# A change to a kernel

A Trainium2 kernel in raw Bass. Each change is traced through the code before it is run; then its result is given, and at the end why.

## The inputs

From the reference program:

~~~python
D_MODEL = 1024
BATCH = 1
SEQ = 512
DEPTH = 1
N_META = 16
BLOCK = 128
MLA_HEADS = 8
QK_NOPE = 64
QK_ROPE = 32
V_HEAD = 64
Q_LORA = 256
KV_LORA = 128
ROPE_THETA = 10000.0
MLA_WIDTH = MLA_HEADS * V_HEAD
CONV_CH = 512
CONV_K = 31
CONV_WIDTH = CONV_CH
MIX_WIDTH = MLA_WIDTH + CONV_WIDTH
IN_COLS = 2 * CONV_CH + Q_LORA + KV_LORA + QK_ROPE
N_KEYS = 128
N_EXPERTS = N_KEYS * N_KEYS
PEER_HEADS = 8
PEER_DK = 128
PEER_DK_HALF = PEER_DK // 2
PEER_TOPK = 16
PEER_CHUNK = 128
NORM_EPS = 1e-6
N_HEADS = 16
HEAD_DIM = 64
ATTN_WIDTH = N_HEADS * HEAD_DIM
KV_LATENT = 128
IDX_HEADS = 8
IDX_DIM = 64
TOPK_MAX = 256
Q_BLOCK = 128
RNN_WIDTH = 1024
RNN_BLOCKS = 16
RNN_BLOCK_DIM = RNN_WIDTH // RNN_BLOCKS
CONV_WIDTH_2 = 4
LRU_C = 8.0
SPLITS = (ATTN_WIDTH, KV_LATENT, IDX_HEADS * IDX_DIM, IDX_DIM, IDX_HEADS, ATTN_WIDTH, RNN_WIDTH, RNN_WIDTH, 2 * D_MODEL)
IN_WIDTH = sum(SPLITS)
_drawn_inputs = setup_inputs
def setup_inputs(seed=0):
    out = dict(first_inputs(seed))
    for name, value in second_inputs(seed + 1).items():
        if name != "x":
            out[name + "_2"] = value
    return out
def setup_inputs(seed=0):
    import zlib
    import numpy as np
    out = dict(_drawn_inputs(seed))
    spreads = {}
    factors = {'g_q': 3.404,
     'g_conv_ln': 2.803,
     'b_conv_ln': 3.157,
     'g_out_attn': 3.22,
     'g_out_conv': 3.092,
     'g_ffn_norm': 5.393,
     'norm_gain_2': 3.874,
     'b_merge_2': 28.15,
     'kv_norm_gain_2': 8.0,
     'idx_ln_gain_2': 5.772,
     'idx_ln_bias_2': 6.702,
     'conv_b_2': 7.345,
     'b_rg_a_2': 64.0,
     'b_rg_x_2': 64.0,
     'final_norm_gain_2': 31.141}
    for name, (base, spread) in spreads.items():
        noise = np.random.default_rng([zlib.crc32(name.encode()), seed]).standard_normal(out[name].shape)
        drawn = base * np.exp(spread * noise) if base else spread * noise
        out[name] = __import__('jax').numpy.asarray(drawn.astype(out[name].dtype))
    for name, factor in factors.items():
        out[name] = (out[name] * factor).astype(out[name].dtype)
    return out
~~~

## The kernel

This version passes the check below. Parts that the changes do not touch are left out, as marked.

~~~python
from contextlib import ExitStack
import numpy as np
import concourse.bass as bass
from concourse import mybir
F32 = mybir.dt.float32
F32R = mybir.dt.float32r
BF16 = mybir.dt.bfloat16
U32 = mybir.dt.uint32
ALU = mybir.AluOpType
ACT = mybir.ActivationFunctionType
AX = mybir.AxisListType
D = 1024
META = 16
S = 512
T = META + S
KT = D // 128
# ... lines 17 to 31 left out
SPILLED = 9
# ... lines 33 to 37 left out
FETCH = 128
# ... lines 39 to 46 left out
SC = 1.0 / (96.0 ** 0.5)
W_IN, W_OUT, W_Q, W_SPILL, W_EXP = 0, 12, 20, 28, 28 + 8 * SPILLED
# ... lines 49 to 84 left out
class Signal:
    def __init__(self, sem, step=1):
        self.sem, self.step = sem, step
        self.count, self.counts, self.planned = 0, {}, False
    def tell(self, *events):
        self.count += self.step
        for event in events:
            self.counts[event] = self.count
        return self.sem, self.step
    def at(self, *event):
        event = event[0] if len(event) == 1 else event
        return self.sem, self.counts[event] if self.planned else 1
class Plan:
    def step(self, *args, **kwargs):
        return self
    wait_ge = then_inc = dma_start = matmul = transpose = activation = copy = mul = sqrt = memset = step
    tensor_tensor = tensor_scalar = scalar_tensor_tensor = tensor_tensor_scan = tensor_reduce = step
    tensor_copy = reciprocal = max = max_index = match_replace = indirect_dma_start = step
def build_program(nc, hT, wstream, gains, consts, trig, w_uq, w_ukv, keys, w_uk, w_uv, w_rg, u_rows, v_rows, out):
    gdram = nc.dram_tensor("g_scratch", (128, BLOCKS, 128, 32), F32, kind="Internal").ap()
    adram = nc.dram_tensor("a_scratch", (128, SPILLED * 8, REST), F32, kind="Internal").ap()
    ctx = ExitStack()
    signals = []
    def signal(name, step=1):
        s = Signal(ctx.enter_context(nc.semaphore(name)), step)
        signals.append(s)
        return s
    def sb(stack, name, shape, dt=F32):
        return stack.enter_context(nc.sbuf_tensor(name, shape, dt))
    banks = [ctx.enter_context(nc.psum_tensor(f"bank{i}", [128, 512], F32)) for i in range(4)]
    wide = [ctx.enter_context(nc.psum_tensor(f"wide{i}", [128, 1024], F32)) for i in range(2)]
    h = sb(ctx, "h", [128, KT, T])
    X = ExitStack()
# ... lines 118 to 124 stand in the diff
    wl = [sb(ctx, f"wl{i}", [128, 1024], F32R) for i in range(NSPLIT)]
    gn = sb(ctx, "gn", [128, NG])
    cst = sb(ctx, "cst", [128, 1024])
# ... lines 128 to 147 left out
    A = ExitStack()
    trg = sb(A, "trg", [128, T])
    uq = sb(A, "uq", [128, 2048])
    ukv = sb(A, "ukv", [128, 1024])
    cq = sb(A, "cq", [128, 3, T])
    cqn = sb(A, "cqn", [128, 3, T])
    kr = sb(A, "kr", [128, T])
    hc = sb(A, "hc", [128, 4, PADC + T])
    vt = sb(A, "vt", [128, 5, 512])
    kTh = [sb(A, f"kTh{i}", [128, T]) for i in range(2)]
    qTh = [sb(A, f"qTh{i}", [128, 512]) for i in range(2)]
    Pb = [sb(A, f"P{i}", [128, T]) for i in range(4)]
    PTb = [sb(A, f"PT{i}", [128, 640]) for i in range(3)]
    mx = [sb(A, f"mx{i}", [128, 4]) for i in range(6)]
    attn = sb(A, "attn", [128, 4, 512])
    co = sb(A, "co", [128, 4, 512])
# ... lines 164 to 170 stand in the diff
    iota_psum = wide[1][:, 0:128]
    eidx = diag[:, 0, :].bitcast(U32)
    egate, eact, eweight = diag[:, 1, :], diag[:, 2, :], diag[:, 3, :]
# ... lines 174 to 210 left out
    E = ExitStack()
    mixed = sb(E, "mixed", [128, 8, 512])
    ckvT = sb(E, "ckvT", [128, 512])
    ckv = sb(E, "ckv", [128, 4, 128])
    dt_ = [sb(E, f"dt{i}", [128, 128 * (i + 1)]) for i in range(1, 4)]
    uv = sb(E, "uv", [128, 16, 64])
    R = ExitStack()
# ... lines 218 to 220 left out
    rg = sb(R, "rg", [128, 2, 8, 128])
# ... lines 222 to 233 left out
    G = ExitStack()
    qT = sb(G, "qT", [128, 8, 512])
    qlr = [sb(G, f"ql{i}", [128, 512]) for i in range(2)]
    ga = sb(G, "ga", [128, 8, 512])
    ma = sb(G, "ma", [128, 8, 512])
    uk = sb(G, "uk", [128, 8, 128])
# ... lines 240 to 246 left out
    halves = [wide[i // 2][:, 512 * (i % 2):512 * (i % 2) + 512] for i in range(4)]
# ... lines 248 to 258 left out
    gemm = signal("gemm")
# ... lines 260 to 268 left out
    v_mm, v_made = signal("v_mm"), signal("v_made")
    qk_mm, qk_act, qk_dve = signal("qk_mm"), signal("qk_act"), signal("qk_dve")
    scored, row_max, softened, recip, normed = (signal(x) for x in ("scored", "row_max", "softened", "recip", "normed"))
    turned, turned_out, valued, out_scaled = (signal(x) for x in ("turned", "turned_out", "valued", "out_scaled"))
# ... lines 273 to 290 left out
    late_out = signal("late_out")
    lat_mm, lat_q, lat_p, lat_max, lat_soft = (signal(x) for x in ("lat_mm", "lat_q", "lat_p", "lat_max", "lat_soft"))
# ... lines 293 to 299 stand in the diff
    EXPERTS = list(expert_steps())
    U_STEPS = [(n, i) for what, n, i in EXPERTS if what == "U"]
    U_AT = {ni: j for j, ni in enumerate(U_STEPS)}
# ... lines 303 to 305 left out
    rb_oc = cqn[:, 0, :]
    PICKS = fetch_picks()
# ... lines 308 to 313 stand in the diff
    def on_vector(n):
        return n < 2 or W_EXP + 10 <= n < W_IDX and n % 2 == 1
# ... lines 316 to 323 left out
        at, taps = {}, []
# ... lines 325 to 341 left out
    def tensor(pe):
        tile = [0]
        bank_freed = {}
        def take(bank, *freed):
            for s, event in bank_freed.get(bank, ()):
                pe.wait_ge(*s.at(event))
            bank_freed[bank] = freed
# ... lines 349 to 355 left out
        def passes(o, s, xh, xl, a, b, x_ready, ks, shift, *told):
# ... lines 357 to 365 left out
            m.then_inc(*gemm.tell(*told))
# ... lines 367 to 376 left out
        def ones_sums(src, n, bank, col, first, name, rows=128, last=False):
            tts = token_tiles(n)
            for j, (a, m) in enumerate(tts):
                mm = pe.matmul(bank[0:m, col + j:col + j + 1], src[0:rows, a:a + m], ones[0:rows, 0:1],
                               start=first and j == 0, stop=last, skip_group_check=True)
            mm.then_inc(*sums.tell(name))
        def broadcast(name, n, bank):
            for j, (a, m) in enumerate(token_tiles(n)):
                pe.wait_ge(*spread.at(name, j))
                mm = pe.matmul(bank[:, a:a + m], ones[0:m, :], diag[0:m, j, 0:m], start=True, stop=True)
            mm.then_inc(*bcast.tell(name))
# ... lines 388 to 394 left out
        def first_products():
            bs = [[next_bank(("in", i, j), (z_out, ("in", i, j))) for j in range(2)] for i in range(2)]
            for i, k in [(0, 0)] + [(i, k + 1 - i) for k in range(KT - 1) for i in range(2)] + [(1, KT - 1)]:
# ... lines 398 to 405 left out
                for j, (a, b) in enumerate(CH):
# ... lines 407 to 410 left out
                    if k == KT - 1:
                        m.then_inc(*gemm.tell(("in", i, j), *([("tile", i)] if j else [])))
# ... lines 413 to 431 left out
        def project_q(hd, bank=banks[2], key=2):
            take(key, (qk_act, ("q", hd)), (qk_dve, ("qv", hd)))
            for k in range(2):
# ... lines 435 to 455 stand in the diff
                da, db = max(a, d0), min(b, cols)
                mm = pe.matmul(wb[:, da:db], identb[:, :], cmaskb[:, da - d0:db - d0], start=False, stop=True,
                               skip_group_check=True)
            mm.then_inc(*scored.tell(n))
        def turn(n):
            qt = UNITS[n][1]
            P = Pb[n % 4]
            pe.wait_ge(*normed.at(n))
            take(0, (turned_out, n))
            pe.transpose(wide[0][0:META, 640:768], P[:, 0:META], ident)
# ... lines 466 to 484 stand in the diff
                take("wide1", (latent_norm, 1))
                broadcast("q", T, wide[1])
            if c == 2:
                project_q(0, wide[0], "wide0")
                project_k(0, 0, wide[1], "wide1")
# ... lines 490 to 494 left out
            if c == 0:
                pe.wait_ge(*mean.at("kv", 1))
                take("wide0", (latent_norm, 2))
                broadcast("kv", T, wide[0])
            if c == 1:
                pe.wait_ge(*ld_uq.at("uq"))
                pe.wait_ge(*ld_ukv.at("ukv"))
# ... lines 502 to 510 stand in the diff
            for k in range(31):
                pe.wait_ge(*tap_w.at(k))
                pe.matmul(banks[1][:, :], cd[k % ND][:, :], hc[:, 3, k:k + 512], start=k == 0,
                          stop=k == 30).then_inc(*tap_mm.tell(k))
                yield
        def conv_norms(n):
            if n == 23:
# ... lines 518 to 520 left out
                for c in range(4):
                    mm = pe.matmul(banks[1][:, :], inv512[:, :], co[:, c, :], start=c == 0, stop=c == 3)
                mm.then_inc(*conv_mean.tell("mean"))
# ... lines 524 to 529 left out
            if n == 31:
                pe.wait_ge(*mean.at("ln", 0))
                broadcast("ln", 512, banks[1])
        conv_mms = conv_taps()
        for n in range(len(UNITS) + 4):
            if 1 < n < len(UNITS):
                scores(n)
            if n > 0:
# ... lines 538 to 553 stand in the diff
        def half_out(half, m, x_ready):
            n = W_OUT + 4 * half + m // 2
            if m % 2 == 0:
                pe.wait_ge(*w_hi.at(n))
                pe.wait_ge(*w_lo.at(n))
            bank = next_bank(("out", half, m), (h_added, ("out", 1, m)) if half else (out_scaled, m))
            passes(bank[:, :], n % NSPLIT, XH, XL, 0, 512, x_ready, range(4 * half, 4 * half + 4),
# ... lines 561 to 565 left out
        for m in range(8):
            half_out(0, m, attention_ready if m == 0 else None)
            if m == 0:
# ... lines 569 to 573 left out
                pe.wait_ge(*turned_out.at(31))
# ... lines 575 to 606 left out
        def route(tt):
            q0 = tt * 128
            for half in range(2):
# ... lines 610 to 618 left out
                for i in range(4):
                    hd = half * 4 + i
                    for p in range(2):
                        mm = pe.matmul(wide[0][:, p * 512 + i * 128:p * 512 + i * 128 + 128],
                                       qp[64 * p:64 * p + 64, hd, q0:q0 + 128], ky[64 * p:64 * p + 64, hd, :],
                                       start=True, stop=True, skip_group_check=True)
                mm.then_inc(*key_mm.tell((tt, half)))
# ... lines 626 to 633 left out
            for i in range(3):
                mm = pe.transpose(bank[:, i * 128:i * 128 + 128], ijg[:, i, :], ident)
            mm.then_inc(*ijg_mm.tell(tt))
        def scatter(t0):
            for q in range(t0 // 4, t0 // 4 + 2):
                bank = next_bank(("scat", q), (scat_out, q))
                for i in range(4):
                    pe.wait_ge(*hot_gate.at(4 * q + i))
                    mm = pe.matmul(bank[:, i * 128:i * 128 + 128], hots[q % 4][1][:, i, :], hots[q % 4][0][:, i, :],
# ... lines 643 to 654 left out
        for what, n, i in EXPERTS:
# ... lines 656 to 658 left out
            else:
                product(WTH[n % 2], WTL[n % 2], *weighted(("V", n, i), (h_added, ("V", n, i))),
                        x_ready=wt_ready(n) if i == 0 else None)
                if (n, i) == (N_GROUPS - 2, 6):
                    pe.wait_ge(*row_sum_out.at("sbuf"))
                    pe.wait_ge(*picked.at("u", 127))
                    for k in range(KT):
                        mm = pe.transpose(wide[0][:, k * 128:k * 128 + 128], xtok[:, k, :], ident)
# ... lines 667 to 681 left out
        bank = next_bank("wx", (idx_out, ("wx",)))
        pe.wait_ge(*idx_step.at("w"))
        for j in range(4):
            mm = pe.matmul(bank[:, j * 8:j * 8 + 8], tmp[0][64:96, j * 128:j * 128 + 128], ident[64:96, 64:72],
                           start=True, stop=True, skip_group_check=True)
        mm.then_inc(*idx_mm.tell("wx"))
        bank = next_bank("mean", (idx_step, "centred"))
# ... lines 689 to 691 left out
        pe.wait_ge(*scaled.at("two", 7))
# ... lines 693 to 700 left out
        def latent_keys():
# ... lines 702 to 710 left out
            for j in range(4):
                mm = pe.transpose(bank[:, j * 128:j * 128 + 128], ckvT[:, j * 128:j * 128 + 128], ident)
            mm.then_inc(*idx_mm.tell("ckv_t"))
# ... lines 714 to 717 left out
        for pair in range(4):
# ... lines 719 to 733 left out
        pe.wait_ge(*ld_rg.at("rg"))
# ... lines 735 to 748 left out
        for what in ("q", "ga", "ma"):
            for m in range(8):
                product(XH, XL, *full((what, m), (late_out, (what, m))))
# ... lines 752 to 766 stand in the diff
            if qt == 0:
# ... lines 768 to 774 stand in the diff
            pe.wait_ge(*lat_norm.at(n))
            if n > 1:
                pe.wait_ge(*lat_turned.at(n - 2))
            for i in range(qt + 1):
                mm = pe.transpose(TB[n % 2][:, i * 128:i * 128 + 128], eP[n % 6][:, i * 128:i * 128 + 128], ident)
            mm.then_inc(*lat_mm.tell(("t", n)))
        def values2(n):
# ... lines 782 to 786 left out
            for i in range(qt + 1):
                mm = pe.matmul(o, ckv[:, i, :], ePT[n % 3][:, i * 128:i * 128 + 128], start=i == 0, stop=i == qt,
                               skip_group_check=True)
            mm.then_inc(*lat_mm.tell(("v", n)))
        def out_head(hd):
# ... lines 792 to 797 stand in the diff
            pe.matmul(PAIR[b0:b0 + 64, :], uv[:, hd, :], tmp[hd % 2][:, 0:512], start=True, stop=True,
                      skip_group_check=True).then_inc(*lat_mm.tell(("o", hd)))
        latent_q(0)
        for n in range(len(UNITS2) + 7):
            if n < len(UNITS2):
# ... lines 803 to 810 stand in the diff
                out_head(UNITS2[n - 6][0] - 1)
                out_head(UNITS2[n - 6][0])
        bank_freed.update({0: [(lat_p, 62)], 1: [(lat_p, 63)], 2: [(lat_o, 15)], 3: [(lat_gated, 7)]})
# ... lines 814 to 854 left out
    def scalar(act):
        tile = [0]
        def split_hi(n):
# ... lines 858 to 860 left out
            if n >= NSPLIT:
                act.wait_ge(*gemm.at("tile", n - NSPLIT))
            act.copy(wh[n % NSPLIT][:, :], wraw[n % NRAW][:, :]).then_inc(*w_hi.tell(n))
# ... lines 864 to 874 left out
        def to_rb(name, n, bank):
            act.wait_ge(*bcast.at(name))
            act.copy((rb_oc if name == "oc" else rb)[:, 0:n], bank[:, 0:n]).then_inc(*rb_ready.tell(name))
# ... lines 878 to 901 left out
        act.copy(identb[:, :], ident).then_inc(*consts_made.tell("identb"))
        act.copy(cmaskb[:, :], cmask).then_inc(*consts_made.tell("cmaskb"))
        act.mul(inv512[:, :], ones, 1.0 / 512.0).then_inc(*consts_made.tell("inv512"))
        act.mul(inv64[:, :], ones, 1.0 / 64.0).then_inc(*consts_made.tell("inv64"))
# ... lines 906 to 919 left out
        def tap_weights(n):
            for k in range(weights[0], min(weights[0] + n, 31)):
                if k >= ND:
                    act.wait_ge(*tap_mm.at(k - ND))
                act.mul(cd[k % ND][:, :], ident, g("conv_w", 3 * 31 + k)).then_inc(*tap_w.tell(k))
                weights[0] += 1
        def conv_evict():
            act.wait_ge(*tap_mm.at(30))
# ... lines 928 to 942 stand in the diff
            if n > 3:
                act.wait_ge(*turned.at(n - 4))
            act.activation(Pb[n % 4][:, 0:cols], wide[n % 2][:, 0:cols], ACT.Exp, bias=mx[n % 6][:, 0:1],
                           accum_out=mx[n % 6][:, 1:2]).then_inc(*softened.tell(n))
# ... lines 947 to 956 stand in the diff
                tap_weights(2)
            stream()
            if c == 2:
                project_q(0, wide[0])
                project_k(0, 0, wide[1])
            for j, (a, b) in enumerate(CH):
                u = tmp[(2 * c + 1) % 3]
                act.wait_ge(*gate_in.at(("u", c, j)))
# ... lines 965 to 970 stand in the diff
            if c == 1:
                for i in range(5):
                    m = META if i == 0 else 128
                    act.wait_ge(*v_mm.at(i))
                    act.copy(vt[0:m, i, :], bank_of["v", i][0:m, :]).then_inc(*v_made.tell(i))
# ... lines 976 to 994 left out
        act.wait_ge(*gemm.at("tile", W_OUT - 1))
        for n in range(len(UNITS) + 4):
            if 0 <= n - 3 < len(UNITS):
                turn(n - 3)
            if n < len(UNITS):
# ... lines 1000 to 1010 stand in the diff
            if n - 4 in (7, 15, 23, 31):
                pair = (n - 4) // 8
                act.wait_ge(*valued.at(n - 4))
                scaled_hi(XH[:, pair, 0:512], banks[3][:, :], g("g_oa", pair), "oa", pair)
                if pair == 0:
                    act.wait_ge(*latent_norm.at(2))
                if pair > 1:
                    act.wait_ge(*added.at("oa", pair - 1))
# ... lines 1019 to 1030 left out
        for c in range(4):
            act.wait_ge(*scaled.at("oc", c))
            act.copy(XH[:, 4 + c, 0:512], co[:, c, :]).then_inc(*x_hi.tell(("oc", c)))
# ... lines 1034 to 1053 left out
        for k in range(KT):
            act.wait_ge(*scaled.at("ffn", k))
            act.copy(XH[:, k, FETCH:S], tmps[k % 5][:, FETCH:S]).then_inc(*x_hi.tell(("ffn", k)))
# ... lines 1057 to 1059 left out
        act.wait_ge(*gemm.at("out", 1, 7))
        act.copy(xtok, wide[0][:, :].rearrange("p (k d) -> p k d", k=KT)).then_inc(*xtok_out.tell("sbuf"))
        act.copy(iota_psum, iota).then_inc(*iota_out.tell("psum"))
# ... lines 1063 to 1109 left out
        for half in range(2):
# ... lines 1111 to 1187 left out
        act.copy(ckvT[:, :], bank_of[("ckv",)][:, :]).then_inc(*idx_out.tell(("ckv",)))
        for n, (j, qt) in enumerate(HEAD_PAIRS):
# ... lines 1190 to 1205 left out
        def branch_in(c):
            stream()
            act.wait_ge(*gemm.at("xr", c))
            if c > 1:
                act.wait_ge(*branch_conv.at(c - 2, 3))
            act.copy(xrs[c % 2][:, 3:515], bank_of["xr", c][:, :]).then_inc(*branch_x.tell(c))
# ... lines 1212 to 1217 left out
        for c in range(8):
# ... lines 1219 to 1230 left out
            act.wait_ge(*gemm.at("gr", c))
# ... lines 1232 to 1234 left out
            if c < 7:
                stream()
                act.wait_ge(*gemm.at("mg", c))
# ... lines 1238 to 1248 left out
            act.copy(hgh[:, c, :], gr_[:, 0:512]).then_inc(*hg_hi.tell(c))
        for m in range(7, 8):
            stream()
            act.wait_ge(*gemm.at("mg", m))
# ... lines 1253 to 1256 left out
        for m in range(8):
            stream()
            act.wait_ge(*gemm.at("q", m))
            act.copy(qT[:, m, :], bank_of["q", m][:, :]).then_inc(*late_out.tell(("q", m)))
        act.wait_ge(*masked.at(3))
        for m in range(8):
            stream()
            act.wait_ge(*gemm.at("ga", m))
            act.activation(ga[:, m, :], bank_of["ga", m][:, :], ACT.Silu).then_inc(*late_out.tell(("ga", m)))
        for m in range(8):
            stream()
# ... lines 1268 to 1278 stand in the diff
                cols = 128 * (UNITS2[n - 3][1] + 1)
                act.wait_ge(*lat_mm.at("t", n - 3))
                if n > 5:
                    act.wait_ge(*lat_mm.at("v", n - 6))
                act.copy(ePT[(n - 3) % 3][:, 0:cols],
                         halves[(n - 3) % 2][:, 0:cols]).then_inc(*lat_turned.tell(n - 3))
            if n < len(UNITS2):
                hd, qt = UNITS2[n]
                cols = 128 * (qt + 1)
# ... lines 1288 to 1295 stand in the diff
                if hd > 1:
                    act.wait_ge(*lat_mm.at("o", hd - 2))
                act.copy(tmp[hd % 2][:, 0:512], (halves[3], banks[2])[hd % 2][:, :]).then_inc(*lat_o.tell(hd))
            if 0 <= n - 6 < len(UNITS2) and UNITS2[n - 6][1] == 3 and UNITS2[n - 6][0] % 2:
                c = UNITS2[n - 6][0] // 2
                act.wait_ge(*lat_gated.at(c))
                act.copy(XH[:, c, 0:512], tmp[2][:, 0:512]).then_inc(*x_hi.tell(("og", c)))
        for m in range(8):
            stream()
        act.wait_ge(*gemm.at("ya", 7))
        for m in range(8):
            act.wait_ge(*mixed_step.at("mix", m))
            act.copy(XH[:, m, 0:512], mixed[:, m, :]).then_inc(*x_hi.tell(("mix", m)))
# ... lines 1309 to 1321 left out
    def vector(dve):
        def statistic(name, n, bank, col, size, slot, after=None):
# ... lines 1324 to 1344 left out
        def diagonals(name, n, slot, after=None):
# ... lines 1346 to 1373 left out
        def evict(i):
            for j, (a, b) in enumerate(CH):
                dve.wait_ge(*gemm.at("in", i, j))
# ... lines 1377 to 1384 left out
        for j, (a, b) in enumerate(CH):
            u, v = tmp[(2 + 2 * j) % 3], tmp[(3 + 2 * j) % 3]
            dve.wait_ge(*gemm.at("in", 3, j))
            dve.wait_ge(*(rope_step.at("kr", 0) if j else x_lo_dve.at("in", 7)))
# ... lines 1389 to 1396 left out
            dve.tensor_tensor(kr[64:96, a:b], kr[64:96, a:b], u[64:96, a:b],
                              ALU.add).then_inc(*rope_step.tell(("kr", j)))
        statistic("q", T, wide[0], 0, 256, 2, after=("in", 4))
        statistic("kv", T, wide[0], 0, 128, 3)
        def taps(slot):
            for c, k in CONV_DVE.get(slot, ()):
# ... lines 1403 to 1409 left out
                    continue
                dve.wait_ge(*tap_dve.at(c, k - 1))
# ... lines 1412 to 1421 stand in the diff
                                     ALU.mult).then_inc(*qk_dve.tell(("qu", hd)))
            dve.scalar_tensor_tensor(v, bank[96:128, 0:512], SC, trg[96:128, META:T], ALU.mult,
                                     ALU.mult).then_inc(*qk_dve.tell(("qv", hd)))
            dve.wait_ge(*qk_dve.at("qv", hd))
            dve.tensor_tensor(qb[64:96, :], u, v, ALU.add).then_inc(*qk_dve.tell(("q", hd)))
# ... lines 1427 to 1435 stand in the diff
            if n > 5:
                dve.wait_ge(*normed.at(n - 6))
            dve.tensor_reduce(mx[n % 6][:, 0:1], wide[n % 2][:, 0:cols], AX.X, ALU.max,
                              negate=True).then_inc(*row_max.tell(n))
        def normalize(n):
            cols = META + 128 * (UNITS[n][1] + 1)
# ... lines 1442 to 1447 left out
            dve.tensor_scalar(P[:, 0:cols], P[:, 0:cols], m[:, 2:3], None, ALU.mult).then_inc(*normed.tell(n))
        for c in range(4):
# ... lines 1450 to 1456 left out
            for j, (a, b) in enumerate(CH):
                dve.wait_ge(*gemm.at("a", c, j))
# ... lines 1459 to 1468 left out
            for j, (a, b) in enumerate(CH):
                dve.wait_ge(*gemm.at("b", c, j))
# ... lines 1471 to 1474 left out
                dve.tensor_tensor(hc[:, c, PADC + a:PADC + b], v[:, a:b], u[:, a:b],
                                  ALU.mult).then_inc(*conv_in.tell((c, j)))
# ... lines 1477 to 1482 stand in the diff
                soften(1)
                normalize(0)
        def conv_norms(n):
            if n in (23, 24):
                dve.wait_ge(*conv_mean.at("mean"))
                for c in ((0, 1), (2, 3))[n - 23]:
                    dve.tensor_tensor(co[:, c, :], co[:, c, :], banks[1][:, :],
# ... lines 1490 to 1502 left out
        for n in range(len(UNITS) + 4):
            if n < len(UNITS):
# ... lines 1505 to 1515 stand in the diff
                pair = (n - 4) // 8
                dve.wait_ge(*squared.at("oa", pair))
                scaled_lo(XL[:, pair, 0:512], banks[3][:, :], g("g_oa", pair), XH[:, pair, 0:512], pair, "oa")
                if pair in (1, 2):
                    add_square(cq[:, 0, 0:512], cq[:, 2, 0:512], "oa", pair)
            conv_norms(n)
        def evict_scaled(m):
            u = tmp[m % 3][:, 0:512]
            dve.wait_ge(*gemm.at("out", 0, m))
# ... lines 1525 to 1551 left out
        for m in range(8):
# ... lines 1553 to 1556 left out
            dve.wait_ge(*gemm.at("out", 1, m))
# ... lines 1558 to 1563 left out
        for k in range(KT):
# ... lines 1565 to 1571 left out
            dve.wait_ge(*gemm.at("qp", k))
            dve.tensor_tensor(qp[:, k, :], bank_of["qp", k][:, :], rb[:, 0:512], ALU.mult).then_inc(*qp_made.tell(k))
            if k % 3 == 1:
                dve.wait_ge(*x_hi.at("ffn", k))
                minus_high(XL[:, k, FETCH:S], tmps[k % 5][:, FETCH:S],
                           XH[:, k, FETCH:S]).then_inc(*x_lo_dve.tell(("ffn", k)))
        dve.tensor_scalar(code[:, 0, :], iota[:, 0:16], 1.0, 128.0, ALU.add, ALU.mult).then_inc(*routed.tell("code 0"))
        dve.tensor_scalar(code[:, 1, :], iota[:, 0:16], 128.0, None, ALU.mult).then_inc(*routed.tell("code"))
        def route(tt):
            for half in range(2):
                units = [(wide[0][:, 512 * p + i * 128:512 * p + i * 128 + 128], 2 * (half * 4 + i) + p)
                         for i in range(4) for p in range(2)]
                yield
                dve.wait_ge(*key_mm.at((tt, half)))
# ... lines 1586 to 1840 left out
        for n, (j, qt) in enumerate(HEAD_PAIRS):
# ... lines 1842 to 1857 left out
        for qt in range(1, 4):
# ... lines 1859 to 1941 left out
        for qt in range(1, 4):
# ... lines 1943 to 1950 left out
        for n in range(len(UNITS2) + 7):
            if n < len(UNITS2):
                hd, qt = UNITS2[n]
                slope = float(np.exp2(np.float32(-8.0 * (hd + 1) / 16)))
                cols = 128 * (qt + 1)
# ... lines 1956 to 1963 left out
            if 0 <= n - 1 < len(UNITS2):
                cols = 128 * (UNITS2[n - 1][1] + 1)
# ... lines 1966 to 2105 left out
    def sync(sp):
# ... lines 2107 to 2185 left out
        sp.dma_start(uv[:, :, :], w_uv).then_inc(*ld_uv.tell("uv"))
        sp.dma_start(rg[:, :, :, :], w_rg).then_inc(*ld_rg.tell("rg"))
        stream(6 + 24 + 8)
        sp.wait_ge(*masked.at(3))
        sp.dma_start(uk[:, :, :], w_uk).then_inc(*ld_uk.tell("uk"))
# ... lines 2191 to 2194 left out
        sp.wait_ge(*st_out.at(KT - 1))
# ... lines 2196 to 2229 left out
def layouts(a):
# ... lines 2231 to 2252 left out
    parts.append(xr[0:1])
    for c in range(8):
        parts += [xr[c + 1:c + 2], gr[c:c + 1]] + ([mg[8 + c:9 + c]] if c < 7 else [])
    parts += [mg[15:16], rp]
    parts += [_tiles(q), _tiles(ga), mg[:8], _tiles(a["w_attn_proj_2"][0]), _tiles(a["w_out_2"][0])]
# ... lines 2258 to 2263 stand in the diff
    rg = zeros(128, 2, 8, 128)
    for i, n in enumerate(("w_rg_a_2", "w_rg_x_2")):
        w = a[n][0].reshape(8, 2, 64, 64).transpose(1, 2, 0, 3)
        rg[0:64, i, :, 0:64] = w[0]
        rg[64:128, i, :, 64:128] = w[1]
# ... lines 2269 to 2278 left out
    cols = []
    for name, n in GAINS:
        if name == "conv_w":
            cols.append(a["conv_w"][0].reshape(31, 4, 128).transpose(2, 1, 0).reshape(128, 124))
        elif name == "conv_w2":
            cols.append(a["conv_w_2"][0].reshape(4, 8, 128).transpose(2, 1, 0).reshape(128, 32))
        else:
            cols.append(_cols(gv[name]))
# ... lines 2287 to 2293 stand in the diff
    from concourse.bass_utils import run_bass_kernel_spmd as _run
    a = {k: np.asarray(v) for k, v in inputs.items()}
    arrays = {k: np.ascontiguousarray(v) for k, v in layouts(a).items()}
    nc = _bacc.Bacc("TRN2", target_bir_lowering=False, num_devices=1)
    args = {k: nc.dram_tensor(f"in_{k}", v.shape, F32, kind="ExternalInput").ap() for k, v in arrays.items()}
# ... lines 2299 to 2303 left out
~~~

## The check

Each version is built for the chip and then run in the instruction-level simulator with its race detector on. The run must end, and the outputs must be finite and agree with the reference within bounds. A version can fail by a data race, a semaphore race, a deadlock, NaN or inf, wrong values, a read of memory that it has not written, or a refusal by the build. The simulator fills memory that was never written with NaN and refuses most reads of bytes that still belong to an earlier tile.

## Change 1, to the kernel above

~~~diff
--- before.py
+++ after.py
@@ -118,7 +118,8 @@
     XH = sb(X, "XH", [128, KT, T], F32R)
     XL = sb(X, "XL", [128, KT, T], F32R)
     X.close()
-    xtok = sb(ctx, "xtok", [128, KT, T])[:, :, 0:FETCH]
+    below_XH = sb(ctx, "below_XH", [128, KT, T])
+    xtok = below_XH[:, :, 0:FETCH]
     below_XL = sb(ctx, "below_XL", [128, KT, T])
     wraw = [sb(ctx, f"wraw{i}", [128, 1024]) for i in range(NRAW)]
     wh = [sb(ctx, f"wh{i}", [128, 1024], F32R) for i in range(NSPLIT)]
@@ -164,7 +165,9 @@
     pq = sb(A, "pq", [128, 2, 512])
     cd = [sb(A, f"cd{i}", [128, 128]) for i in range(ND)]
     acc0 = attn[:, :, :].rearrange("p i t -> p (i t)")[:, 0:T]
-    ukv_v = ukv[:, :].rearrange("p (h e) -> p h e", h=8)[:, :, 64:128]
+    PTb.append(attn[:, :, :].rearrange("p i t -> p (i t)")[:, 1024:1664])
+    kTh += [below_XH[:, 4, :], below_XH[:, 5, :]]
+    qTh += [below_XH[:, 6, 0:512], below_XH[:, 7, 0:512]]
     A.close()
     P = ExitStack()
     fetched = [sb(P, f"fetched{i}", [128, D]) for i in range(NEARLY)]
@@ -293,7 +296,9 @@
     lat_recip, lat_norm, lat_turned, lat_o, lat_gated = (
         signal(x) for x in ("lat_recip", "lat_norm", "lat_turned", "lat_o", "lat_gated"))
     mixed_step = signal("mixed_step")
-    UNITS = [(hd, qt) for hd in range(8) for qt in range(4)]
+    UNITS = [(2 * pair + p, qt) for pair in range(4)
+             for p, qt in ((0, 0), (1, 0), (0, 1), (1, 1), (0, 2), (0, 3), (1, 2), (1, 3))]
+    VALUED = {5: (0, 1), 7: (2, 3), 10: (4, 6), 11: (5, 7)}
     UNITS2 = [(hd, qt) for hd in range(16) for qt in range(4)]
     HEAD_PAIRS = [(2 * pair + p, qt) for pair in range(4) for qt in range(1, 4) for p in range(2)]
     RELUED = [tmp[1], tmp[2], sq[0], rb, tmp[0]]
@@ -308,6 +313,8 @@
     PICKS_AT = fetch_schedule()
     ROWS = [what for what in PICKS if what[0] in ("u", "v")]
     SPILL_STEPS = [j for j, (n, i) in enumerate(U_STEPS) if ORDER[n] < SPILLED]
+    def qlr_of(hd):
+        return qT[:, hd // 2 - 1 + hd % 2, :] if hd // 2 % 2 else qlr[hd % 2][:, :]
     def hots_at(t0):
         q = t0 // 4
         return list(range(q if q == 0 else q + 2, min(q + 4, REST // 4)))
@@ -435,21 +442,21 @@
                 mm = pe.matmul(bank[:, 0:512], uq[:, hd * 256 + k * 128:hd * 256 + k * 128 + 128], cqn[:, k, META:T],
                                start=k == 0, stop=k == 1)
             mm.then_inc(*qk_mm.tell(("q", hd)))
-        def project_k(hd, half, bank=banks[2], key=2):
+        def project_k(pair, half, bank=banks[2], key=2):
             a, b = CH[half]
-            take(key, (qk_act, ("k", hd, half)))
-            pe.matmul(bank[0:64, 0:b - a], ukv[:, hd * 128:hd * 128 + 64], cqn[:, 2, a:b], start=True,
-                      stop=True).then_inc(*qk_mm.tell(("k", hd, half)))
+            take(key, (qk_act, ("k", pair, half)))
+            pe.matmul(bank[:, 0:b - a], ukv[:, pair * 128:pair * 128 + 128], cqn[:, 2, a:b], start=True,
+                      stop=True).then_inc(*qk_mm.tell(("k", pair, half)))
         def scores(n):
             hd, qt = UNITS[n]
             cols, d0 = META + 128 * (qt + 1), META + 128 * qt
-            wb, qb, kb = wide[n % 2], qTh[hd % 2], kTh[hd % 2]
+            wb, qb, kb = wide[n % 2], qTh[hd % 4], kTh[hd % 4]
             take(f"wide{n % 2}", (softened, n))
             if qt == 0:
                 pe.wait_ge(*qk_act.at("q", hd))
                 pe.wait_ge(*qk_dve.at("q", hd))
                 pe.wait_ge(*qk_dve.at("kr", hd))
-                pe.wait_ge(*qk_act.at("k", hd, 1))
+                pe.wait_ge(*qk_act.at("k", hd // 2, 1))
             for a, b in [(0, min(cols, 512))] + ([(512, cols)] if cols > 512 else []):
                 pe.matmul(wb[:, a:b], qb[0:96, qt * 128:qt * 128 + 128], kb[0:96, a:b], start=True, stop=False,
                           skip_group_check=True)
@@ -466,19 +473,22 @@
             for i in range(qt + 1):
                 mm = pe.transpose(banks[0][:, i * 128:i * 128 + 128], P[:, META + i * 128:META + i * 128 + 128], ident)
             mm.then_inc(*turned.tell(n))
-        def values(n):
-            hd, qt = UNITS[n]
-            pt, b0 = PTb[n % 3], 64 * (hd % 2)
-            if hd % 2 == 0 and qt == 0:
+        def values(*units):
+            hd, qt = UNITS[units[0]]
+            if qt == 0:
                 take(3, (squared, ("oa", hd // 2)), (x_lo_dve, ("oa", hd // 2)))
-            pe.wait_ge(*turned_out.at(n))
-            o = banks[3][b0:b0 + 64, qt * 128:qt * 128 + 128]
-            pe.matmul(o, vt[0:META, 0, hd * 64:hd * 64 + 64], pt[0:META, 512:640], start=True, stop=False,
-                      skip_group_check=True)
-            for i in range(qt + 1):
-                mm = pe.matmul(o, vt[:, 1 + i, hd * 64:hd * 64 + 64], pt[:, i * 128:i * 128 + 128], start=False,
-                               stop=i == qt, skip_group_check=True)
-            mm.then_inc(*valued.tell(n))
+            pe.wait_ge(*turned_out.at(units[1]))
+            two = [(vt[:, :, (hd + p) * 64:(hd + p) * 64 + 64], PTb[n % 4],
+                    banks[3][64 * p:64 * p + 64, qt * 128:qt * 128 + 128]) for p, n in enumerate(units)]
+            for v, pt, o in two:
+                pe.matmul(o, v[0:META, 0, :], pt[0:META, 512:640], start=True, stop=False, skip_group_check=True)
+            for i in range(qt):
+                for v, pt, o in two:
+                    pe.matmul(o, v[:, 1 + i, :], pt[:, i * 128:i * 128 + 128], start=False, stop=False,
+                              skip_group_check=True)
+            for n, (v, pt, o) in zip(units, two):
+                pe.matmul(o, v[:, 1 + qt, :], pt[:, qt * 128:qt * 128 + 128], start=False, stop=True,
+                          skip_group_check=True).then_inc(*valued.tell(n))
         for c in range(4):
             product(XH, XL, *halves_of(("a", c), (gate_in, ("v", c))))
             if c == 0:
@@ -502,9 +512,10 @@
                 pe.wait_ge(*latent_norm.at(2))
                 for i, (a, m) in enumerate([(0, META)] + [(META + 128 * i, 128) for i in range(4)]):
                     bank = next_bank(("v", i), (v_made, i))
-                    pe.matmul(bank[0:m, :], cqn[:, 2, a:a + m], ukv_v, start=True, stop=True).then_inc(*v_mm.tell(i))
+                    pe.matmul(bank[0:m, :], cqn[:, 2, a:a + m], ukv[:, 512:1024], start=True, stop=True).then_inc(*v_mm.tell(i))
             if c == 2:
                 project_k(0, 1, wide[1], "wide1")
+                project_q(1, wide[0], "wide0")
         def conv_taps():
             take(1, (conv_out, 3))
             pe.wait_ge(*conv_in.at(3, 1))
@@ -538,16 +549,17 @@
                 next(conv_mms, None)
             if 0 <= n - 3 < len(UNITS):
                 turn(n - 3)
-            if n < len(UNITS) and UNITS[n][0] + 1 < 8:
-                hd, qt = UNITS[n]
-                if qt == 0:
-                    project_q(hd + 1)
-                elif qt < 3:
-                    project_k(hd + 1, qt - 1)
-            if 0 <= n - 4 < len(UNITS):
-                if n == 4:
-                    pe.wait_ge(*v_made.at(4))
-                values(n - 4)
+            if n < 24:
+                pair, step = n // 8 + 1, n % 8
+                if step in (0, 2):
+                    project_q(2 * pair + step // 2)
+                elif step in (4, 5):
+                    project_k(pair, step - 4)
+            if n == 5:
+                pe.wait_ge(*v_made.at(4))
+            for step, units in VALUED.items():
+                if n >= step and (n - step) % 8 == 0 and n - step < 32:
+                    values(*(n - step + u for u in units))
             if n < 16:
                 next(conv_mms, None)
             conv_norms(n)
@@ -752,15 +764,17 @@
         for b in range(4):
             take(b)
         LQ, SB, TB, OB, PAIR = halves[2], banks[0:2], halves[0:2], [halves[3], banks[2]], banks[3]
-        def latent_q(hd):
-            b0 = 64 * (hd % 2)
-            if hd == 0:
+        def latent_q(pair):
+            if pair == 0:
                 pe.wait_ge(*ld_uk.at("uk"))
                 pe.wait_ge(*idx_step.at("ckvn"))
             else:
-                pe.wait_ge(*lat_q.at(hd - 1))
-            pe.matmul(LQ, uk[b0:b0 + 64, hd // 2, :], qT[b0:b0 + 64, hd // 2, :], start=True,
-                      stop=True).then_inc(*lat_mm.tell(("q", hd)))
+                pe.wait_ge(*lat_q.at(2 * pair - 1))
+            if pair > 2:
+                pe.wait_ge(*lat_gated.at(pair - 3))
+            for p, bank in enumerate((LQ, PAIR)):
+                pe.matmul(bank[:, :], uk[64 * p:64 * p + 64, pair, :], qT[64 * p:64 * p + 64, pair, :], start=True,
+                          stop=True).then_inc(*lat_mm.tell(("q", 2 * pair + p)))
         def scores2(n):
             hd, qt = UNITS2[n]
             cols = 128 * (qt + 1)
@@ -768,7 +782,7 @@
                 pe.wait_ge(*lat_q.at(hd))
             if n > 1:
                 pe.wait_ge(*lat_p.at(n - 2))
-            pe.matmul(SB[n % 2][:, 0:cols], qlr[hd % 2][:, qt * 128:qt * 128 + 128], ckvT[:, 0:cols], start=True,
+            pe.matmul(SB[n % 2][:, 0:cols], qlr_of(hd)[:, qt * 128:qt * 128 + 128], ckvT[:, 0:cols], start=True,
                       stop=True).then_inc(*lat_mm.tell(("s", n)))
         def turn2(n):
             qt = UNITS2[n][1]
@@ -792,6 +806,8 @@
             b0 = 64 * (hd % 2)
             if hd % 2 == 0 and hd > 1:
                 pe.wait_ge(*lat_gated.at(hd // 2 - 1))
+            if hd % 2 == 0 and hd < 12:
+                pe.wait_ge(*lat_q.at(hd + 5))
             if hd == 0:
                 pe.wait_ge(*ld_uv.at("uv"))
             pe.wait_ge(*lat_o.at(hd))
@@ -803,8 +819,8 @@
                 scores2(n)
             if 0 <= n - 3 < len(UNITS2):
                 turn2(n - 3)
-            if n < len(UNITS2) and UNITS2[n][1] == 1 and UNITS2[n][0] + 1 < 16:
-                latent_q(UNITS2[n][0] + 1)
+            if n % 8 == 2 and n < 56:
+                latent_q(n // 8 + 1)
             if 0 <= n - 4 < len(UNITS2):
                 values2(n - 4)
             if 0 <= n - 6 < len(UNITS2) and UNITS2[n - 6][1] == 3 and UNITS2[n - 6][0] % 2:
@@ -928,15 +944,16 @@
             act.activation(co[:, 3, :], banks[1][:, :], ACT.Identity, bias=g("conv_b", 3)).then_inc(*conv_out.tell(3))
         def project_q(hd, bank):
             act.wait_ge(*qk_mm.at("q", hd))
-            if hd > 1:
-                act.wait_ge(*scored.at(4 * hd - 5))
-            act.mul(qTh[hd % 2][0:64, :], bank[0:64, 0:512], SC).then_inc(*qk_act.tell(("q", hd)))
-        def project_k(hd, half, bank):
+            if hd > 3:
+                act.wait_ge(*scored.at(8 * (hd // 2) - 9))
+            act.mul(qTh[hd % 4][0:64, :], bank[0:64, 0:512], SC).then_inc(*qk_act.tell(("q", hd)))
+        def project_k(pair, half, bank):
             a, b = CH[half]
-            act.wait_ge(*qk_mm.at("k", hd, half))
-            if hd > 1:
-                act.wait_ge(*scored.at(4 * hd - 5))
-            act.copy(kTh[hd % 2][0:64, a:b], bank[0:64, 0:b - a]).then_inc(*qk_act.tell(("k", hd, half)))
+            act.wait_ge(*qk_mm.at("k", pair, half))
+            if pair > 1:
+                act.wait_ge(*scored.at(8 * pair - 9))
+            act.copy(kTh[2 * pair % 4][0:64, a:b], bank[0:64, 0:b - a])
+            act.copy(kTh[2 * pair % 4 + 1][0:64, a:b], bank[64:128, 0:b - a]).then_inc(*qk_act.tell(("k", pair, half)))
         def soften(n):
             cols = META + 128 * (UNITS[n][1] + 1)
             act.wait_ge(*row_max.at(n))
@@ -947,10 +964,10 @@
         def turn(n):
             cols = 128 * (UNITS[n][1] + 1)
             act.wait_ge(*turned.at(n))
-            if n > 2:
-                act.wait_ge(*valued.at(n - 3))
-            act.copy(PTb[n % 3][0:META, 512:640], wide[0][0:META, 640:768])
-            act.copy(PTb[n % 3][:, 0:cols], banks[0][:, 0:cols]).then_inc(*turned_out.tell(n))
+            if n > 3:
+                act.wait_ge(*valued.at(n - 4))
+            act.copy(PTb[n % 4][0:META, 512:640], wide[0][0:META, 640:768])
+            act.copy(PTb[n % 4][:, 0:cols], banks[0][:, 0:cols]).then_inc(*turned_out.tell(n))
         for c in range(4):
             stream()
             if c == 3:
@@ -965,6 +982,7 @@
                 act.activation(u[:, a:b], u[:, a:b], ACT.Sigmoid).then_inc(*gate_sig.tell((c, j)))
             if c == 2:
                 project_k(0, 1, wide[1])
+                project_q(1, wide[0])
             if c == 3:
                 soften(0)
                 soften(1)
@@ -1000,11 +1018,11 @@
                 hd, qt = UNITS[n]
                 if n > 1:
                     soften(n)
-                if hd + 1 < 8:
-                    if qt == 0:
-                        project_q(hd + 1, banks[2])
-                    elif qt < 3:
-                        project_k(hd + 1, qt - 1, banks[2])
+                pair, step = n // 8 + 1, n % 8
+                if pair < 4 and step in (0, 2):
+                    project_q(2 * pair + step // 2, banks[2])
+                elif pair < 4 and step in (4, 5):
+                    project_k(pair, step - 4, banks[2])
             tap_weights(2)
             if n == 16:
                 conv_evict()
@@ -1268,11 +1286,12 @@
             act.wait_ge(*gemm.at("ma", m))
             act.activation(ma[:, m, :], bank_of["ma", m][:, :], ACT.Sigmoid,
                            bias=g("b_merge", m)).then_inc(*late_out.tell(("ma", m)))
-        def latent_q(hd):
-            act.wait_ge(*lat_mm.at("q", hd))
-            if hd > 1:
-                act.wait_ge(*lat_mm.at("s", 4 * hd - 5))
-            act.mul(qlr[hd % 2][:, :], halves[2], 0.125).then_inc(*lat_q.tell(hd))
+        def latent_q(pair):
+            act.wait_ge(*lat_mm.at("q", 2 * pair + 1))
+            if pair > 1:
+                act.wait_ge(*lat_mm.at("s", 8 * pair - 9))
+            for p, bank in enumerate((halves[2], banks[3][:, :])):
+                act.mul(qlr_of(2 * pair + p), bank, 0.125).then_inc(*lat_q.tell(2 * pair + p))
         latent_q(0)
         for n in range(len(UNITS2) + 7):
             if 0 <= n - 3 < len(UNITS2):
@@ -1288,8 +1307,8 @@
                 act.wait_ge(*lat_max.at(n))
                 act.activation(eP[n % 6][:, 0:cols], eP[n % 6][:, 0:cols], ACT.Exp, bias=emx[n % 6][:, 0:1],
                                accum_out=emx[n % 6][:, 1:2]).then_inc(*lat_soft.tell(n))
-                if qt == 1 and hd + 1 < 16:
-                    latent_q(hd + 1)
+                if n % 8 == 2 and n < 56:
+                    latent_q(n // 8 + 1)
             if 0 <= n - 4 < len(UNITS2) and UNITS2[n - 4][1] == 3:
                 hd = UNITS2[n - 4][0]
                 act.wait_ge(*lat_mm.at("v", n - 4))
@@ -1412,10 +1431,10 @@
                 dve.scalar_tensor_tensor(co[:, c, :], x, w, co[:, c, :], ALU.mult, ALU.add).then_inc(
                     *tap_dve.tell((c, k), *(["end"] if (c, k) == (2, 30) else [])))
         def project_q(hd, bank):
-            u, v, qb = pq[64:96, 0, :], pq[64:96, 1, :], qTh[hd % 2]
+            u, v, qb = pq[64:96, 0, :], pq[64:96, 1, :], qTh[hd % 4]
             dve.wait_ge(*qk_mm.at("q", hd))
-            if hd > 1:
-                dve.wait_ge(*scored.at(4 * hd - 5))
+            if hd > 3:
+                dve.wait_ge(*scored.at(8 * (hd // 2) - 9))
             if hd > 0:
                 dve.wait_ge(*qk_dve.at("q", hd - 1))
             dve.scalar_tensor_tensor(u, bank[64:96, 0:512], SC, trg[64:96, META:T], ALU.mult,
@@ -1427,9 +1446,9 @@
         def copy_kr(hd):
             if hd == 0:
                 dve.wait_ge(*rope_step.at("kr", 1))
-            if hd > 1:
-                dve.wait_ge(*scored.at(4 * hd - 5))
-            dve.tensor_copy(kTh[hd % 2][64:96, :], kr[64:96, :]).then_inc(*qk_dve.tell(("kr", hd)))
+            if hd > 3:
+                dve.wait_ge(*scored.at(8 * (hd // 2) - 9))
+            dve.tensor_copy(kTh[hd % 4][64:96, :], kr[64:96, :]).then_inc(*qk_dve.tell(("kr", hd)))
         def soften(n):
             cols = META + 128 * (UNITS[n][1] + 1)
             dve.wait_ge(*scored.at(n))
@@ -1477,6 +1496,8 @@
             if c == 2:
                 project_q(0, wide[0])
                 copy_kr(0)
+                project_q(1, wide[0])
+                copy_kr(1)
             taps(("end", c))
             if c == 3:
                 soften(0)
@@ -1505,11 +1526,13 @@
                 hd, qt = UNITS[n]
                 if n > 1:
                     soften(n)
-                if hd + 1 < 8:
-                    if qt == 0:
-                        project_q(hd + 1, banks[2])
-                    elif qt == 1:
-                        copy_kr(hd + 1)
+                pair, step = n // 8 + 1, n % 8
+                if pair < 4 and step in (0, 2):
+                    if n == 0:
+                        dve.wait_ge(*gemm.at("tile", W_OUT - 1))
+                    project_q(2 * pair + step // 2, banks[2])
+                elif pair < 4 and step in (4, 5):
+                    copy_kr(2 * pair + step - 4)
             if 1 < n <= len(UNITS):
                 normalize(n - 1)
             if n - 4 in (7, 15, 23, 31):
@@ -2258,6 +2281,7 @@
     wstream = np.concatenate(parts, 0)
     uq = a["w_uq"][0].reshape(2, 128, 8, 96)
     uq = np.concatenate([uq, uq[..., 80:96], uq[..., 64:80]], -1).transpose(1, 2, 0, 3).reshape(128, 2048)
+    ukv = a["w_ukv"][0].reshape(128, 8, 2, 64).transpose(0, 2, 1, 3).reshape(128, 1024)
     keys = a["peer_keys"][0].transpose(1, 3, 0, 2).reshape(128, 8, 128)
     uk = a["w_uk_2"][0].reshape(8, 2, 128, 64).transpose(1, 3, 0, 2).reshape(128, 8, 128)
     uv = a["w_uv_2"][0].transpose(1, 0, 2)
@@ -2287,7 +2311,7 @@
     c, t = _constants()
     return {
         "hT": hT, "wstream": wstream, "gains": np.concatenate(cols, 1), "consts": c, "trig": t, "w_uq": uq,
-        "u_rows": a["peer_u"][0], "v_rows": a["peer_v"][0], "w_ukv": a["w_ukv"][0], "keys": keys, "w_uk": uk, "w_uv": uv, "w_rg": rg,
+        "u_rows": a["peer_u"][0], "v_rows": a["peer_v"][0], "w_ukv": ukv, "keys": keys, "w_uk": uk, "w_uv": uv, "w_rg": rg,
     }
 def kernel(**inputs):
     import concourse.bacc as _bacc
~~~

### Trace

1. Hunks in order.
   - `xtok` becomes a view of the new name `below_XH` (same `[128, KT, T]` allocation).
   - `PTb` gains a fourth slot in `attn`, flat columns 1024:1664. `kTh` and `qTh` gain two slots each in `below_XH[:, 4..7]`. `ukv_v` goes.
   - `UNITS` is reordered by head pairs; `VALUED` is new; `qlr_of` puts odd pairs' queries into `qT`.
   - PE: `project_k` works per pair, `values` per two units on banks[3], the V product reads `ukv[:, 512:1024]`, `project_q(1)` moves to c == 2, and the loop schedule changes.
   - PE latent part: `latent_q(pair)` writes halves[2] and banks[3]; `out_head` gains a `lat_q` wait.
   - ACT and DVE get the matching schedules, with `scored.at(8*...-9)` and `lat_mm.at("s", 8*pair-9)`.
   - The host permutes `w_ukv`.

2. Host layout. `reshape(128, 8, 2, 64).transpose(0, 2, 1, 3)` gives columns 0:512 as K of heads 0..7 and 512:1024 as V. `ukv[:, pair*128:pair*128+128]` is K of heads 2p and 2p+1. ACT copies bank rows 0:64 to `kTh[2*pair % 4]` and rows 64:128 to the next slot. V column hd*64 is head hd, as `vt[..., hd*64]` expects. `ukv_v` has no remaining printed use.

3. ACT's second copy reads partitions 64:128 and writes 0:64. Is the shift legal? Both starts are quadrant starts, and DVE's `v` is written at 64:96 from `bank[96:128]` in running code. Output is F32 SBUF, input F32 PSUM, and ACT may read PSUM. The first copy has no increment, but the Trainium skill's page on PSUM states ScalarE's queue is strict FIFO, and the second copy's completion carries the event.

4. New slots in `below_XH`. X is closed before `below_XH` is allocated, so it lies on XH. XH[:, 4..7] holds the input until the twelfth input tile. ACT has `act.wait_ge(*gemm.at("tile", W_OUT - 1))` before its loop, ahead of `project_q(2)`. DVE runs its first write there at n == 0, and the added wait on the same tile precedes it; `copy_kr(2)` comes at n = 4, later on DVE. The tile event is told at the last half. The next XH[:, 4+c] writer is ACT after its loop, where `soften(31)` has waited for `row_max(31)`, hence `scored(31)`. The oa writes use XH[:, 0..3] only. The overlay is covered at both ends.

5. Slot reuse. Heads 4,5 reuse slots 0,1, last read by units 0..7; `8*(4//2)-9 = 7`. Heads 6,7 reuse 2,3, read by units 8..15; the count is 15. K for pair 2 waits `scored.at(7)`, for pair 3 `scored.at(15)`. Every overwritten slot has its final reader behind the wait.

6. First trips. Unit 1 is now head 1, so it needs `qTh[1]` and `kTh[1]` before the loop. PE at c == 2: q0, k00, later k(0,1), q1. ACT runs q0, k00, gates, k(0,1), q1. DVE runs q0, kr0, q1, kr1. PE's q1 take of wide0 needs `("q",0)` and `("qv",0)`. Can DVE reach `project_q(0)`? It first needs the b products and `gate_sig`; ACT issues the latter before k(0,1). The b product's exact line is left out, but `project_q(1)` is the last statement of the PE loop body, so it follows. No cycle appears. `scores` at qt == 0 waits for q, kr and `("k", 0, 1)`, for unit 1 too.

7. Loop: PE projects q2 at n=0, q3 at 2, k(1,0) at 4, k(1,1) at 5; then q4 at 8; the last is k(3,1) at n=21. ACT matches with the same steps. DVE does q2, q3, kr2, kr3. Unit 8 is first scored at n=8, after all of these.

8. Values. Pairs (0,1) at n=5, (2,3) at 7, (4,6) at 10, (5,7) at 11; these have qt 0,1,2,3 with both heads. The last are (28,30) at 34 and (29,31) at 35, inside `range(36)`. `turned_out.at(units[1])` covers the smaller index. PE transposes unit n-3 first, so unit 6 (n=9) and unit 7 (n=10) are ready. `v_made.at(4)` is waited before n=5's call.

9. Four PT slots: ACT's `turn(m)` waits `valued.at(m-4)`. m=8 needs unit 4 (PE n=10) while ACT is at n=11; m=9 needs unit 5 (n=11), ACT at 12; m=12 needs unit 8 (n=13), ACT at 15. Tell order is 4,6,5,7, so `at(5)` is 6 and `at(6)` is 5. Is an out-of-order count dangerous? Matmuls complete in program order, so count 6 means 4, 6 and 5 finished. `valued.at(7)` is 8, covering the whole bank for ACT at n=11; PE reuses bank 3 at n=13 after `squared` and `x_lo_dve`.

10. Interleaved groups in banks[3]: head 2p writes rows 0:64, head 2p+1 rows 64:128. The PSUM page's zero region is bank × written quadrants, so each `start=True` clears only its own two quadrants. The next qt's start leaves earlier data intact, only bits clear. The sums stand.

11. Wide banks. `turn` writes wide[0][0:META, 640:768]. Only qt 3 scores reach columns above 512; they sit at indices 5 and 7 of each eight, both odd, so on wide[1]. No collision with softmax reads in wide[0].

12. `PTb[3]` is flat 1024:1664 of 2048; `acc0` is 0:528, disjoint. Other users of `attn` would be in left-out lines; the printed ones show none.

13. Latent queries. Pair 1 goes to qT[:, 0] and [:, 1], pair 3 to 2,3, pair 5 to 4,5, pair 7 to 6,7. Pair 1 still reads qT[:, 1]; ACT waits `lat_mm.at("q", 2*pair+1)`, after both products. Higher rows are untouched. Pair 2 rewrites `qlr` after `("s", 7)`, pair 4 after `("s", 23)`, the ends of pairs 0 and 2. Any later reuse of `qT` would lie in left-out lines.

14. PAIR sharing. latent_q(q) runs at n=8q-6, out_head of pair p at n=8p+13. latent_q(3) at 18 follows pair 0's output at 13 and waits `lat_gated.at(0)`; latent_q(7) at 50 follows pair 4's at 45 and waits 4. latent_q(2) at 10 precedes any output. out_head(0) waits `lat_q.at(5)`, the second of pair 2; out_head(10) waits 15; later ones have no newer latent product. `lat_q.at(2*pair-1)` protects both banks between products. Initially `take(b)` over banks 0..3 covers banks[3]. The two products use different row tiles but different banks, which the collision rule permits.

15. Deadlock there: gated(0) needs outputs at n=13 and is wanted at 18; ACT's pair 2 read at n=10 needs only `("s", 7)`. Both lie behind.

16. The forecast is that the version runs clean. The riskiest new access is DVE's write into `qTh[2]` over XH[:, 6], closed by the added `dve.wait_ge(*gemm.at("tile", W_OUT - 1))`. The remaining risk lies in unseen users of `attn` and `qT`.

Verdict before the run: it passes the check (chance of passing: 82 in 100).

### Result

The version passed the check.

## Why change 1 passed

A near version failed with a data race:

~~~text
PsumBankConflict: PSUM bank conflict (core 0): PE WRITE(wide0) and the earlier Activation READ(wide0) both use PSUM bank 5, partitions 0-31, and nothing orders them: the earlier instruction is Activation instruction #90 and engine PE is only synchronized with Activation instructions through #88.
Prior Instruction I-18308 : ACT TensorCopy wait:S[turned]>=3 out=[dt.float32@PT2_set+512:[[640, 16], [1, 128]]] in=[dt.float32@wide0_set+640:[[1024, 16], [1, 128]]] 
[cut]
~~~

From that version to this one (the hunks that bear on the fault; 3 others are left out):

~~~diff
--- before.py
+++ after.py
@@ -296,5 +297,7 @@
         signal(x) for x in ("lat_recip", "lat_norm", "lat_turned", "lat_o", "lat_gated"))
     mixed_step = signal("mixed_step")
-    UNITS = [(2 * pair + p, qt) for pair in range(4) for qt in range(4) for p in range(2)]
+    UNITS = [(2 * pair + p, qt) for pair in range(4)
+             for p, qt in ((0, 0), (1, 0), (0, 1), (1, 1), (0, 2), (0, 3), (1, 2), (1, 3))]
+    VALUED = {5: (0, 1), 7: (2, 3), 10: (4, 6), 11: (5, 7)}
     UNITS2 = [(hd, qt) for hd in range(16) for qt in range(4)]
     HEAD_PAIRS = [(2 * pair + p, qt) for pair in range(4) for qt in range(1, 4) for p in range(2)]
@@ -471,20 +474,20 @@
                 mm = pe.transpose(banks[0][:, i * 128:i * 128 + 128], P[:, META + i * 128:META + i * 128 + 128], ident)
             mm.then_inc(*turned.tell(n))
-        def values(n):
-            hd, qt = UNITS[n]
+        def values(*units):
+            hd, qt = UNITS[units[0]]
             if qt == 0:
                 take(3, (squared, ("oa", hd // 2)), (x_lo_dve, ("oa", hd // 2)))
-            pe.wait_ge(*turned_out.at(n + 1))
-            units = [(vt[:, :, (hd + p) * 64:(hd + p) * 64 + 64], PTb[(n + p) % 3],
-                      banks[3][64 * p:64 * p + 64, qt * 128:qt * 128 + 128]) for p in range(2)]
-            for v, pt, o in units:
+            pe.wait_ge(*turned_out.at(units[1]))
+            two = [(vt[:, :, (hd + p) * 64:(hd + p) * 64 + 64], PTb[n % 4],
+                    banks[3][64 * p:64 * p + 64, qt * 128:qt * 128 + 128]) for p, n in enumerate(units)]
+            for v, pt, o in two:
                 pe.matmul(o, v[0:META, 0, :], pt[0:META, 512:640], start=True, stop=False, skip_group_check=True)
             for i in range(qt):
-                for v, pt, o in units:
+                for v, pt, o in two:
                     pe.matmul(o, v[:, 1 + i, :], pt[:, i * 128:i * 128 + 128], start=False, stop=False,
                               skip_group_check=True)
-            for p, (v, pt, o) in enumerate(units):
+            for n, (v, pt, o) in zip(units, two):
                 pe.matmul(o, v[:, 1 + qt, :], pt[:, qt * 128:qt * 128 + 128], start=False, stop=True,
-                          skip_group_check=True).then_inc(*valued.tell(n + p))
+                          skip_group_check=True).then_inc(*valued.tell(n))
         for c in range(4):
             product(XH, XL, *halves_of(("a", c), (gate_in, ("v", c))))
~~~

The easiest place to break is bank 5, the upper half of `wide[0]`. `turn` on PE writes `wide[0][0:META, 640:768]` there and ACT copies it out. Scores reach that bank only when `cols` exceeds 512: qt 3 gives 16 + 512 = 528, qt 2 only 400.

In the near version `for qt in range(4) for p in range(2)` put qt 3 at positions 6 and 7 of each eight. Unit 6 is even, so `wb = wide[n % 2]` sent columns 512:528 into bank 5. At n = 6 PE runs `scores(6)` before `turn(3)`. Of the `turned_out` counts it had by then waited only for those of units 0 and 1, the latter through `take(0, ...)` in `turn(2)` and through `values`. Its wait for `softened` of unit 4, in `take("wide0", ...)`, does not help, since ACT runs `soften(4)` before `turn(2)`. ACT's copy for unit 2 was unordered. The message names that copy (`turned` >= 3, `PT2_set`); the PE write is likely `scores(6)`.

The new `UNITS` order puts qt 3 at positions 5 and 7, both odd, so those scores stay in `wide[1]`. In the earlier passing kernel qt 3 stood at n % 4 == 3, also odd.

The rule is in the message and in the Trainium skill's page on PSUM: two engines on one bank and quadrant need an order, whatever the columns. By that page an overlap on the chip raises `PSUM_COLLISION` (not run).

The trace in hindsight. The forecast was right. Step 11 decided it: "they sit at indices 5 and 7 of each eight, both odd". It names softmax reads, however, and not ACT's copy of `wide[0][0:META, 640:768]`, the access that collided in the near version.

Step 9 is false: "`at(5)` is 6 and `at(6)` is 5". Told 4, 6, 5, 7 after four earlier tells, they are 7 and 6. "count 6 means 4, 6 and 5 finished" is false too: it means 4 and 6. The waits still hold.

Step 15 is false: "needs only `("s", 7)`"; ACT also waits for `("q", 5)`, issued by PE at n = 10.

Steps 12 and 13 rested on possible left-out users of `attn` and `qT`; the pass settles those doubts for the checker.

To carry over. When units that alternate between two PSUM buffers by index parity are reordered, recompute which parity the widest unit gets, and check whether its last columns enter a bank that another engine reads for a different purpose without an order.
